# A change to a kernel

A Trainium2 kernel in raw Bass. Each change is traced through the code before it is run; then its result is given, and at the end why.

## The inputs

From the reference program:

~~~python
D_MODEL = 2048
BATCH = 1
SEQ = 256
DEPTH = 1
GMLP_CHUNK = 128
GMLP_GROUPS = 4
GMLP_GROUP_DIM = 128
GMLP_WIDTH = GMLP_GROUPS * GMLP_GROUP_DIM
DN_HEADS = 8
DN_HEAD_DIM = 128
DN_WIDTH = DN_HEADS * DN_HEAD_DIM
DN_CONV = 4
DN_CHUNK = 64
XA_HEADS = 4
XA_HEAD_DIM = 128
XA_WIDTH = XA_HEADS * XA_HEAD_DIM
N_MEM = 256
MIX_WIDTH = GMLP_WIDTH + DN_WIDTH + XA_WIDTH
EPS = 1e-6
SEG_WIDTHS = (GMLP_WIDTH, GMLP_WIDTH, GMLP_WIDTH,
              DN_WIDTH, DN_WIDTH, DN_WIDTH, DN_WIDTH, DN_HEADS, DN_HEADS,
              XA_WIDTH, XA_WIDTH)
IN_WIDTH = sum(SEG_WIDTHS)
SPLIT_POINTS = tuple(sum(SEG_WIDTHS[:i + 1]) for i in range(len(SEG_WIDTHS) - 1))
CHUNK = 64
Q_BLOCK = 2 * CHUNK
HEAD_DIM = 128
SB_HEADS = 8
FOX_HEADS = 8
SB_WIDTH = SB_HEADS * HEAD_DIM
FOX_WIDTH = FOX_HEADS * HEAD_DIM
IN_SPLITS = [SB_WIDTH, SB_WIDTH, SB_WIDTH,
             FOX_WIDTH, FOX_WIDTH, FOX_WIDTH,
             FOX_HEADS,
             D_MODEL, D_MODEL]
PEER_HEADS = 8
def setup_inputs(seed=0):
    out = dict(first_inputs(seed))
    for name, value in second_inputs(seed + 1).items():
        if name != "x":
            out[name + "_2"] = value
    return out
def setup_inputs(seed=0):
    import zlib
    import numpy as np
    out = dict(_drawn_inputs(seed))
    spreads = {}
    factors = {'mem_norm_g': 4.917,
     'norm_mix_gain_2': 2.681,
     'norm_final_gain_2': 7.358,
     'norm_ffn_gain_2': 4.768}
    for name, (base, spread) in spreads.items():
        noise = np.random.default_rng([zlib.crc32(name.encode()), seed]).standard_normal(out[name].shape)
        drawn = base * np.exp(spread * noise) if base else spread * noise
        out[name] = __import__('jax').numpy.asarray(drawn.astype(out[name].dtype))
    for name, factor in factors.items():
        out[name] = (out[name] * factor).astype(out[name].dtype)
    return out
~~~

## The kernel

This version passes the check below. Parts that the changes do not touch are left out, as marked.

~~~python
import concourse.bass as bass
from concourse import mybir
from concourse.alu_op_type import AluOpType as ALU
from contextlib import ExitStack
F32 = mybir.dt.float32
F32R = mybir.dt.float32r
U32 = mybir.dt.uint32
ACT = mybir.ActivationFunctionType
AX = mybir.AxisListType.X
P = 128
D = 2048
KT = D // P
S = 256
TT = S // P
EPS = 1e-6
SCALE = float(P) ** -0.5
# ... lines 17 to 19 left out
XA_HEADS = 4
GROUPS = 4
# ... lines 22 to 26 left out
RING = 4
# ... lines 28 to 30 left out
KV_UNITS, IN_UNITS, OUT_UNITS, IN2_UNITS, BR_UNITS = 8, 52, KT, 80, KT // 2 * 2
EXPERT_CHUNKS = 8
CHUNK_UNITS = 2 * KT
U_KV = 0
U_IN = U_KV + KV_UNITS
U_OUT = U_IN + IN_UNITS
# ... lines 37 to 43 left out
IDENT, ONES, TRI_LE, TRI_LT, TRI_GT, C64_LE, C64_GT, IOTA, LEVEL0 = range(9)
# ... lines 45 to 63 left out
class Chain:
# ... lines 65 to 71 left out
    def loop(self, start, end, per, body):
        base, s0 = self.n, self.steps
        with self.eng.Fori(start, end) as i:
            self.n = i * per + (base - start * per)
            body(i)
        assert self.steps - s0 == per, (self.steps - s0, per)
        self.n = base + (end - start) * per
def program(nc, ap, out, g_dram):
    ctx = ExitStack()
    with ctx:
        base = [16512]
        def at(name, shape, off, dt=F32):
            return nc.alloc_sbuf_tensor_at(name, shape, dt, offset=off)
# ... lines 85 to 91 left out
        K = 1024
# ... lines 93 to 95 left out
        X = at("X", [P, KT, S], take(16 * K))
        o_T = take(16 * K)
        T16 = at("T16", [P, KT, S], o_T)
        o_hi, o_lo = take(16 * K), take(16 * K)
# ... lines 100 to 107 left out
        rstd = at("rstd", [P, S], take(S * 4))
        o_A = base[0]
        A = lambda k: o_A + int(k * K)
        def c(n):
            return cst[:, n, :]
        ab_bias, a_log, f_bias, eps = small[:, 16:32], small[:, 32:40], small[:, 40:48], small[:, 9:10]
        ident = c(IDENT)
        ones = c(ONES)
        mixed = at("mixed", [P, KT, S], A(0))
        qkv = at("qkv", [P, 24, S], A(16))
        cq = at("cq", [P, XA_HEADS, S], A(40))
        gv = at("gv", [P, GROUPS, S], A(44))
        gz = at("gz", [P, GROUPS, S], A(48))
        mk = at("mk", [P, XA_HEADS, S], A(52))
        mvt = at("mvt", [P, TT, XA_HEADS, P], A(56))
        stage = at("stage", [P, 2, S + TAPS - 1], A(60))
        ycv = at("ycv", [P, 2, S], A(62.25))
        mem_in = at("mem_in", [P, KT, S], A(16))
        wab = at("wab", [P, KT, 24], A(44))
        mvf = at("mvf", [P, XA_HEADS, S], A(32))
        xa_p = at("xa_p", [P, 8, S], o_T)
# ... lines 129 to 137 stand in the diff
        ait = at("ait", [P, 16, P], o_lo + 8 * K)
        pt = at("pt", [P, 16, P], o_T)
        qt = at("qt", [P, 16, P], o_T + 8 * K)
        dec = at("dec", [P, 16, P], A(40))
        xt = at("xt", [P, 16, P], A(48))
        expr = at("expr", [P, 8, S], A(48))
        st = [at("st0", [P, 8, P], A(48)), at("st1", [P, 8, P], A(56))]
        vn = at("vn", [P, 8, P], A(52))
        odn = at("odn", [P, 8, S], o_lo)
        odn_sq = at("odn_sq", [P, 8, S], o_T)
# ... lines 148 to 151 left out
        nx = at("nx", [P, 16], sm)
        rs = at("rs", [P, 16], sm + 64)
        gbt = at("gbt", [P, TT, 2, 8], sm + 128)
        gcol = at("gcol", [P, TT, 2, 8], sm + 256)
        ecol = at("ecol", [P, TT, 2, 8], sm + 384)
        bex = at("bex", [P, TT, 8], sm + 512)
        gc8 = at("gc8", [8, S], sm + 640)
        bt8 = at("bt8", [8, S], sm + 640 + K)
        ab16 = at("ab16", [16, S], sm + 640)
# ... lines 161 to 168 stand in the diff
        qb = at("qb", [P, 8, S], A(8))
        kb = at("kb", [P, 8, S], A(16))
        vb2 = at("vb2", [P, 8, S], A(24))
        sga = at("sga", [P, KT, S], A(32))
        sgb = at("sgb", [P, KT, S], A(48))
        za = at("za", [P, 8, 384], o_hi)
        zb = at("zb", [P, 8, 384], o_hi + 12 * K)
        vtk = at("vtk", [P, 8, TT, P], o_hi + 24 * K)
        nfx = at("nfx", [P, 16], sm)
        rfx = at("rfx", [P, 16], sm + 64)
        fl = at("fl", [P, TT, 8], sm + 128)
        fcol = at("fcol", [P, TT, 8], sm + 192)
        f8 = at("f8", [8, S], sm + 128 + K)
        ft8 = at("ft8", [8, S], sm + 128 + K)
        cf8 = at("cf8", [8, S], sm + 128 + 2 * K)
        skt = at("skt", [P, 16, P], A(16))
        picks = at("picks", [P, TT, 3, P], A(24))
        sc = at("sc", [P, TT, 16, P], A(32))
# ... lines 187 to 207 left out
        banks = ctx.enter_context(nc.psum_tensor("banks", [P, 8, 512], F32))
        unit_ps = banks[:, 0:2, :]
        ps = banks[:, 2:8, :]
        psf = ps.rearrange("p b n -> p (b n)")
        ps_a = banks[:, 4:8, :].rearrange("p b n -> p (b n)")
        ps_b = banks[:, 0:4, :].rearrange("p b n -> p (b n)")
        raw_in = [sem(f"raw_in{r}") for r in range(RING)]
        hi_ready, lo_ready, pe_half = sem("hi_ready"), sem("lo_ready"), sem("pe_half")
        evac = [sem("evac0"), sem("evac1")]
        v_chain, a_chain = sem("v_chain"), sem("a_chain")
        cst_in, mem_ld, x_ld, ws_ld, sk_ld, out_st = (sem(n) for n in ("cst_in", "mem_ld", "x_ld", "ws_ld", "sk_ld", "out_st"))
        norm_sq, norm_sum, norm_std = (sem(n) for n in ("norm_sq", "norm_sum", "norm_std"))
        lin_src, lin_hi, lin_lo, lin_lo2 = sem("lin_src"), sem("lin_hi"), sem("lin_lo"), sem("lin_lo2")
        conv_y, conv_used = sem("conv_y"), sem("conv_used")
        signals = {}
        def sg(name):
            if name not in signals:
                signals[name] = sem(name)
            return signals[name]
# ... lines 227 to 239 left out
        def _(sp):
            sp.dma_start(mem_in[:], ap["mem"]).then_inc(mem_ld, 16)
            sp.dma_start(cst[:], ap["consts"]).then_inc(cst_in, 16)
            sp.dma_start(gains[:], ap["gains"]).then_inc(cst_in, 16)
            sp.dma_start(cw[:], ap["conv"]).then_inc(cst_in, 16)
            sp.dma_start(wab[:], ap["w_abf"]).then_inc(cst_in, 16)
            sp.dma_start(small[:, 0:1], ap["dn_g"]).then_inc(cst_in, 16)
            sp.dma_start(small[:, 1:9], ap["gmlp_ln"]).then_inc(cst_in, 16)
            sp.dma_start(small[:, 16:48], ap["head_rows"]).then_inc(cst_in, 16)
            sp.dma_start(X[:], ap["x"]).then_inc(x_ld, 16)
            def load(src, u0, i, j):
                lead = i * 8 + (2 * (u0 + j) - 6)
                if not (isinstance(lead, int) and lead <= 0):
                    sp.wait_ge(lo_ready, lead)
                n = i * RING + j
                sp.dma_start(raw[:, j, :, :].rearrange("p k m -> p (k m)"),
                             src[bass.ds(n, 1)].rearrange("a p n -> p (a n)")).then_inc(raw_in[j], 16)
            def stream(src, n, u0, first=0):
                with sp.Fori(first, n // RING) as i:
                    for j in range(RING):
                        load(src, u0, i, j)
# ... lines 261 to 272 stand in the diff
            stream(ap["w_out2"], OUT_UNITS, U_OUT2)
            sp.wait_ge(lin_lo2, 2 * 6)
            sp.dma_start(skt[:], ap["sub_keys"]).then_inc(sk_ld, 16)
            stream(ap["w_q"], OUT_UNITS, U_Q)
            stream(ap["w_exp"], EXPERT_CHUNKS * CHUNK_UNITS, U_EXP)
        @block.gpsimd
        def _(pool):
            def lower(n):
                with pool.Fori(0, n) as i:
                    for j in range(RING):
                        for h in range(2):
                            s = (2 * j + h) % 4
                            pool.wait_ge(hi_ready, i * 8 + (2 * j + h + 1))
                            pool.tensor_tensor(wlo[:, s, :, :], raw[:, j, h * HALF:(h + 1) * HALF, :],
                                               whi[:, s, :, :].bitcast(F32), ALU.subtract).then_inc(lo_ready, 1)
            lower(U_END // RING)
        @block.scalar
        def _(act):
            step = Chain(act, a_chain)
            def conv_unit(i, u0, d):
                j = d % RING
                act.wait_ge(raw_in[j], i * 16 + 16 * ((u0 + d) // RING + 1))
                for h in range(2):
                    lead = i * 8 + (2 * (u0 + d) + h - 3)
                    if not (isinstance(i, int) and lead <= 0):
                        act.wait_ge(pe_half, lead)
                    act.activation(whi[:, (2 * j + h) % 4, :, :], raw[:, j, h * HALF:(h + 1) * HALF, :],
                                   ACT.Copy).then_inc(hi_ready, 1)
            def segment(u0, n, body=None, first=False, after=None):
                def run(i):
                    for j in range(RING):
                        if u0 + j + 1 < U_END or not isinstance(i, int):
                            conv_unit(i, u0, j + 1)
                        if body:
                            body(i, j, u0)
                        if after and j in after:
                            after[j]()
                if after:
                    assert n == RING
                    return run(0)
                if first:
                    run(0)
                with act.Fori(1 if first else 0, n // RING) as i:
                    run(i)
            def into(dst, func):
                def body(i, j, u0):
                    act.wait_ge(pe_half, i * 8 + (2 * (u0 + j) + 2))
                    act.activation(dst[:, bass.ds(i * RING + j, 1), :], unit_ps[:, j % 2:j % 2 + 1, 0:S], func
                                   ).then_inc(evac[j % 2], 1)
                return body
            def wait_units(u):
                act.wait_ge(evac[0], u // 2)
                act.wait_ge(evac[1], u // 2)
            def norm_squares(n, src):
                for q in range(4):
                    act.activation(T16[:, 4 * q:4 * q + 4, :], src[:, 4 * q:4 * q + 4, :], ACT.Square).then_inc(norm_sq, 1)
            def residual_segment(n, u0):
                segment(u0, 8)
                for q in range(4):
                    act.wait_ge(evac[0], (u0 + 4 * q + 4) // 2)
                    act.wait_ge(evac[1], (u0 + 4 * q + 4) // 2)
                    act.activation(T16[:, 4 * q:4 * q + 4, :], X[:, 4 * q:4 * q + 4, :], ACT.Square).then_inc(norm_sq, 1)
# ... lines 335 to 338 left out
            def rsqrt_of(dst, sums, n):
                step(act.activation(dst, sums, ACT.Ln, scale=1.0 / n, bias=eps))
                return act.activation(dst, dst, ACT.Exp, scale=-0.5)
            def norm_root(n):
# ... lines 343 to 345 left out
                rsqrt_of(rstd[:], psf[:, 0:S], D).then_inc(norm_std, 1)
# ... lines 347 to 354 left out
            conv_unit(0, 0, 0)
# ... lines 356 to 362 left out
            act.wait_ge(sg("kv_done"), 1)
            upper([(lin_src, 4 + q + 1) for q in range(4)])
            segment(U_IN, 4)
            cz = mixed[:, 12:16, :]
            segment(U_IN + 4, 4, into(cz, ACT.Silu))
            segment(U_IN + 8, 4, into(gz, ACT.Silu))
            act.wait_ge(sg("ab_in"), 1)
            step(act.activation(splus[:], gbt[:, :, 0, :], ACT.Abs))
            step(act.activation(splus[:], splus[:], ACT.Exp, scale=-1.0))
# ... lines 372 to 418 stand in the diff
            for g in range(4):
                act.wait_ge(sg("inv_p0"), g + 1)
                act.activation(pt[:, 4 * g:4 * g + 4, :].rearrange("p a n -> p (a n)"), ps[:, g, :], ACT.Copy
                               ).then_inc(sg("inv_upd"), 1)
            with act.Fori(1, LEVELS) as lev:
                for g in range(4):
                    act.wait_ge(sg("inv_x"), lev * 4 + (g - 3))
# ... lines 426 to 428 left out
            act.activation(kcd[:].rearrange("p a n -> p (a n)"), psf[:, 0:2048], ACT.Copy, scale=-1.0).then_inc(sg("kcd"), 1)
            for cch in range(CHUNKS):
                cols = slice(cch * CHUNK, (cch + 1) * CHUNK)
                act.wait_ge(sg("o_out"), cch + 1)
                act.activation(odn_sq[:, :, cols], odn[:, :, cols], ACT.Square).then_inc(sg("odn_sq"), 1)
                act.wait_ge(sg("odn_ss"), cch + 1)
                rsqrt_of(odn_rs[:, :, cols], ps[:, 5, :].rearrange("p (h n) -> p h n", h=8), P).then_inc(sg("odn_rs"), 1)
            upper([(sg("mixed_done"), CHUNKS)] * 4, mixed)
            residual_segment(2, U_OUT)
# ... lines 438 to 442 left out
            segment(U_IN2, 16, into(sga, ACT.Sigmoid))
# ... lines 444 to 447 left out
            act.activation(fl[:], fl[:], ACT.Ln, bias=1.0).then_inc(sg("f_ln"), 1)
            segment(U_IN2 + 32, 48)
            for g in range(2):
# ... lines 451 to 453 left out
                act.activation(za_g[g], za_g[g], ACT.Ln, bias=1.0).then_inc(sg("sb_ln"), 1)
            for g in range(2):
                act.wait_ge(sg("sb_arg"), g + 1)
                act.activation(zb_g[g], zb_g[g], ACT.Exp).then_inc(sg("sb_exp"), 1)
            for g in range(2):
                act.wait_ge(sg("fx_max"), g + 1)
                for n in range(2 * GH):
                    src = za_g[g][:, n * P:(n + 1) * P] if n < GH else za_g[g][:, GH * P + (n - GH) * S:GH * P + (n - GH + 1) * S]
                    col = slice(2 * GH * g + n, 2 * GH * g + n + 1)
                    act.activation(src, src, ACT.Exp, bias=nfx[:, col], accum_out=rfx[:, col]).then_inc(sg("fx_exp"), 1)
# ... lines 464 to 492 left out
            def exp_gates():
                act.wait_ge(sg("gate_arg"), 1)
                g3 = picks[:, :, 2, :]
                act.activation(g3, g3, ACT.Exp).then_inc(sg("gate_exp"), 1)
            for kind, e in ORDER:
# ... lines 498 to 505 left out
                elif (kind, e) == ("up", 2):
                    done = 0
                    for q in range(3):
                        after = {}
# ... lines 510 to 537 left out
        def _(dve):
# ... lines 539 to 552 left out
            def lower_half(n, half, src=T16):
                for q in (2 * half, 2 * half + 1):
                    dve.wait_ge(lin_hi, 4 * n + q + 1)
                    dve.tensor_tensor(xlo[:, 4 * q:4 * q + 4, :], src[:, 4 * q:4 * q + 4, :],
                                      xhi[:, 4 * q:4 * q + 4, :].bitcast(F32), ALU.subtract).then_inc((lin_lo, lin_lo2)[half], 1)
# ... lines 558 to 560 left out
            def segment(u0, n, body):
                with dve.Fori(0, n // RING) as i:
                    for j in range(RING):
                        dve.wait_ge(pe_half, i * 8 + (2 * (u0 + j) + 2))
                        body(i, j).then_inc(evac[j % 2], 1)
            def blk(t, i, j):
                return t[:, bass.ds(i * RING + j, 1), :]
            def into(dst, scale=None):
                def body(i, j):
                    src = unit_ps[:, j % 2:j % 2 + 1, 0:S]
                    if scale is None:
                        return dve.tensor_copy(blk(dst, i, j), src)
                    return dve.tensor_scalar(blk(dst, i, j), src, scale, None, ALU.mult)
                return body
            def add_to_x(i, j):
                return dve.tensor_tensor(blk(X, i, j), unit_ps[:, j % 2:j % 2 + 1, 0:S], blk(X, i, j), ALU.add)
# ... lines 577 to 579 left out
            dve.tensor_tensor(wab_lo[:], wab[:], wab_hi[:].bitcast(F32), ALU.subtract).then_inc(sg("wab_lo"), 1)
            dve.memset(eps, EPS).then_inc(sg("eps_set"), 1)
            dve.wait_ge(mem_ld, 16)
            norm(0, mem_in, G_MEM, T16, 0)
            segment(U_KV, 4, into(mk))
            segment(U_KV + 4, 4, into(mvf))
            dve.wait_ge(evac[0], KV_UNITS // 2)
            dve.wait_ge(evac[1], KV_UNITS // 2)
            dve.wait_ge(x_ld, 16)
            dve.wait_ge(sg("mv_t"), 1)
            dve.tensor_copy(mvt[:].rearrange("p a h n -> p (a h n)"), psf[:, 1024:2048]).then_inc(sg("kv_done"), 1)
            norm(1, X, G_LN, T16, 1)
            segment(U_IN, 4, into(cq, SCALE))
            dve.wait_ge(sg("ab_mm"), 1)
            dve.tensor_copy(ab16[:], psf[0:16, 0:S]).then_inc(sg("ab_row"), 1)
# ... lines 595 to 604 stand in the diff
            dve.tensor_copy(gcol[:].rearrange("p a b h -> p (a b h)"), psf[:, 768:800]).then_inc(sg("gcol_in"), 1)
            dve.wait_ge(sg("ecol"), 1)
            step(dve.tensor_tensor(bex[:], gbt[:, :, 1, :], ecol[:, :, 0, :], ALU.mult))
            dve.wait_ge(sg("stage_zero"), 1)
            def conv(i):
                for j in range(RING):
                    s = stage[:, j % 2, :]
                    w = lambda k: cw[:, bass.ds(i * RING + j, 1), k:k + 1].rearrange("p a k -> p (a k)")
                    y = ycv[:, j % 2, :]
# ... lines 614 to 620 stand in the diff
                        ins = dve.scalar_tensor_tensor(y, s[:, k:k + S], w(k), y, ALU.mult, ALU.add)
                        if k < TAPS - 1:
# ... lines 623 to 664 stand in the diff
            for h in range(8):
                for t in range(TT):
                    dve.tensor_scalar(dec[:, 2 * h + t, :], ps_a[:, h * S + t * P:h * S + (t + 1) * P],
                                      gcol[:, t, 0, h:h + 1], 0.0, ALU.subtract, ALU.min).then_inc(sg("dec_arg"), 1)
            dve.wait_ge(sg("k_t"), 1)
            for t in range(TT):
                step(dve.tensor_tensor(v4(kbg)[:, :, t, :], pk[:, :, t, :], bex[:, t, :].unsqueeze(2).broadcast_to([P, 8, P]), ALU.mult))
                ins = dve.tensor_tensor(v4(kd)[:, :, t, :], pk[:, :, t, :], ecol[:, t, 1, :].unsqueeze(2).broadcast_to([P, 8, P]), ALU.mult)
# ... lines 673 to 677 left out
            step(dve.tensor_tensor(dec[:], dec[:], c(C64_LE).unsqueeze(1).broadcast_to([P, 16, P]), ALU.mult))
            dve.wait_ge(sg("kk"), 1)
            dve.tensor_tensor(f3(at_), ps_a, f3(dec), ALU.mult).then_inc(sg("kk_out"), 1)
            dve.wait_ge(sg("v_dt"), 1)
            for t in range(TT):
                ins = dve.tensor_tensor(v4(vb)[:, :, t, :], pk[:, :, t, :], gbt[:, t, 1, :].unsqueeze(2).broadcast_to([P, 8, P]), ALU.mult)
# ... lines 684 to 688 left out
            dve.tensor_tensor(f3(ait), ps_a, f3(dec), ALU.mult).then_inc(sg("qk_out"), 1)
# ... lines 690 to 697 left out
            for g in range(4):
                step(dve.tensor_tensor(flat4(at_, g), ps_b[:, g * 512:(g + 1) * 512], flat4(at_, g), ALU.mult))
                step(dve.tensor_tensor(four(dec, g), four(at_, g), c(LEVEL0).unsqueeze(1).broadcast_to([P, 4, P]), ALU.mult))
                dve.tensor_tensor(four(qt, g), ident.unsqueeze(1).broadcast_to([P, 4, P]), four(dec, g), ALU.subtract).then_inc(sg("inv_q0"), 1)
            dve.wait_ge(sg("inv_q0"), 4)
            for g in range(4):
                dve.tensor_tensor(four(dec, g), four(at_, g), c(LEVEL0 + 1).unsqueeze(1).broadcast_to([P, 4, P]), ALU.mult).then_inc(sg("inv_a"), 1)
            def level(lev, last=False):
# ... lines 706 to 710 left out
                for g in range(4):
                    dve.wait_ge(sg("inv_pq"), lev * 4 + (g - 3))
                    step(dve.tensor_tensor(flat4(pt, g), flat4(pt, g), pq(g)[0], ALU.subtract))
                    dve.tensor_tensor(flat4(qt, g), flat4(qt, g), pq(g)[1], ALU.subtract).then_inc(sg("inv_upd"), 1)
# ... lines 715 to 751 left out
            dve.tensor_tensor(fcol[:], psf[:, S:S + 16].rearrange("p (a n) -> p a n", a=TT),
                              f_bias.unsqueeze(1).broadcast_to([P, TT, 8]), ALU.add).then_inc(sg("f_in"), 1)
            dve.wait_ge(sg("f_ln"), 1)
            dve.scalar_tensor_tensor(fcol[:], fcol[:], 0.0, fl[:], ALU.min, ALU.subtract).then_inc(sg("f_col"), 1)
# ... lines 756 to 775 left out
            for g in range(2):
                dve.wait_ge(sg("sb_suffix"), g + 1)
                dve.tensor_tensor(zb_g[g], zb_g[g], at_banks[g][:, 0:SCORES], ALU.subtract).then_inc(sg("sb_arg"), 1)
# ... lines 779 to 789 left out
            for g in range(2):
# ... lines 791 to 800 left out
                dve.tensor_reduce(nfx[:, n + GH:n + 2 * GH], l1(fa), AX, ALU.max, negate=True).then_inc(sg("fx_max"), 1)
            for g in range(2):
# ... lines 803 to 807 left out
                dve.tensor_tensor(l1(fa), l1(fa), rfx[:, n + GH:n + 2 * GH].unsqueeze(2).broadcast_to([P, GH, S]), ALU.mult).then_inc(sg("fx_p"), 1)
# ... lines 809 to 815 left out
            with dve.Fori(0, BR_UNITS // 2) as i:
# ... lines 817 to 819 left out
                dve.tensor_tensor(ga, unit_ps[:, 0, :], ga, ALU.mult).then_inc(evac[0], 1)
                dve.wait_ge(pe_half, i * 4 + (2 * U_BR + 4))
                dve.tensor_tensor(gb, unit_ps[:, 1, :], gb, ALU.mult).then_inc(evac[1], 1)
                dve.wait_ge(evac[1], i + (U_BR // 2 + 1))
# ... lines 824 to 871 left out
            for t in range(TT):
# ... lines 873 to 875 left out
                dve.tensor_tensor(g3, g3, gs[:].unsqueeze(2).broadcast_to([P, 8, TOPK]), ALU.mult).then_inc(sg("picked"), 1)
                dve.wait_ge(sg("picked"), t + 1)
            dve.wait_ge(sg("picks_t"), 1)
            for a in range(3):
                dve.tensor_copy(sel[:, a, :].rearrange("p (t n) -> p t n", t=TT),
                                psf[:, 2048:3072].rearrange("p (t a n) -> p t a n", t=TT, a=4)[:, :, a, :]).then_inc(sg("sel"), 1)
            dve.wait_ge(sg("sel"), 3)
            def onehots(g16):
                for b8 in range(0, ONEHOTS, 8):
# ... lines 885 to 887 left out
                    dve.tensor_tensor(oh2[:, b8:b8 + 8, :], c(IOTA).unsqueeze(1).broadcast_to([P, 8, P]),
                                      row.unsqueeze(2).broadcast_to([P, 8, P]), ALU.is_equal).then_inc(sg("oh2"), 1)
# ... lines 890 to 895 left out
            def gate_quarter(e, q):
                upper, lower_ = gated(e)
                if q == 0:
                    u = first_unit("up", e)
                    dve.wait_ge(evac[0], (u + KT) // 2)
                    dve.wait_ge(evac[1], (u + KT) // 2)
# ... lines 902 to 912 left out
                dve.tensor_tensor(lower_[:, ks, :], h, upper[:, ks, :].bitcast(F32), ALU.subtract).then_inc(sg("hid_lo"), 1)
            for e in range(EXPERT_CHUNKS):
# ... lines 915 to 920 left out
                else:
                    for q in range(4):
                        gate_quarter(e + 1, q)
                        for j in range(4):
                            dve.wait_ge(pe_half, 2 * (u0 + 4 * q + j) + 2)
                            add_to_x(q, j).then_inc(evac[j % 2], 1)
            norm(5, X, G_OUT, T16, done=sg("result"))
        @block.tensor
        def _(pe):
            def mm(o, lhsT, rhs, start=True, stop=True, **k):
                return nc.tensor.matmul(o, lhsT, rhs, start=start, stop=stop, **k)
            def unit_body(u, j, hi, lo, par, paired=False, ready=None):
                s0 = (2 * j) % 4
                o = unit_ps[:, j % 2, :]
                if not (isinstance(par, int) and par == 0):
                    pe.wait_ge(evac[j % 2], par)
# ... lines 937 to 954 left out
            def segment(u0, n, paired=False, hi=xhi, lo=xlo, ready=None):
                first = int(ready is not None)
                for j in range(2 * first):
                    unit_body(u0, j, hi, lo, u0 // 2, paired, ready)
                with pe.Fori(first, n // 2) as i:
                    for j in range(2):
                        unit_body(i * 2 + u0, j, hi, lo, i + u0 // 2, paired)
# ... lines 962 to 973 left out
            def tr(o, i, idn=None):
                return nc.tensor.transpose(o, i, ident if idn is None else idn)
# ... lines 976 to 978 left out
            pe.wait_ge(evac[0], KV_UNITS // 2)
            pe.wait_ge(evac[1], KV_UNITS // 2)
            for t in range(TT):
                for h in range(XA_HEADS):
                    z = tr(psf[:, 1024 + (t * 4 + h) * P:1024 + (t * 4 + h + 1) * P], mvf[:, h, t * P:(t + 1) * P])
# ... lines 984 to 991 left out
            def by_token(rows, n, done):
                for t in range(TT):
                    z = tr(psf[:, S + t * n:S + (t + 1) * n], rows[:, t * P:(t + 1) * P], ident[0:n, 0:n])
                z.then_inc(done, 1)
            segment(U_IN, 4, ready=1)
            pe.wait_ge(sg("wab_lo"), 1)
            narrow(0, 16, sg("ab_mm"))
# ... lines 999 to 1007 stand in the diff
            for t in range(TT):
# ... lines 1009 to 1064 stand in the diff
                for t in range(TT):
                    o = psf[:, 1024 + (2 * g + t) * P:1024 + (2 * g + t + 1) * P]
# ... lines 1067 to 1079 stand in the diff
            pe.wait_ge(sg("exp_row"), 1)
            for n in range(16):
                kk = qkv[:, 8 + n // 2, (n % 2) * P:(n % 2 + 1) * P]
                z = mm(ps_a[:, n * P:(n + 1) * P], kk, kk)
            z.then_inc(sg("kk"), 1)
            pe.wait_ge(sg("kk_out"), 1)
            for n in range(16):
                sl = slice((n % 2) * P, (n % 2 + 1) * P)
                z = mm(ps_a[:, n * P:(n + 1) * P], qkv[:, 8 + n // 2, sl], qkv[:, n // 2, sl])
            z.then_inc(sg("qk"), 1)
            pe.wait_ge(sg("v_tok"), 1)
            rows(ps_b, bt8, sg("beta_bc"))
            for g in range(4):
                if g == 0:
                    pe.wait_ge(sg("inv_q0"), 4)
                for n in range(4 * g, 4 * g + 4):
                    z = tr(ps[:, g, (n % 4) * P:(n % 4 + 1) * P], qt[:, n, :])
                z.then_inc(sg("inv_p0"), 1)
            pe.wait_ge(sg("inv_upd"), 4)
            with pe.Fori(1, LEVELS) as lev:
# ... lines 1100 to 1119 left out
            def out_sums(cch):
# ... lines 1121 to 1123 left out
                mm(ps[:, 5, :], ones, odn_sq[:, :, cch * CHUNK:(cch + 1) * CHUNK]).then_inc(sg("odn_ss"), 1)
# ... lines 1125 to 1161 left out
            mm(psf[0:8, 1024 + P:1024 + S], fcol[:, 1, :], c(TRI_LE), False, True).then_inc(sg("cumf_mm"), 1)
            segment(U_IN2 + 48, 32)
            def wait_units(u):
                pe.wait_ge(evac[0], u // 2)
                pe.wait_ge(evac[1], u // 2)
# ... lines 1167 to 1241 left out
            def transpose_picks():
                pe.wait_ge(sg("picked"), TT)
# ... lines 1244 to 1275 left out
def kernel(**inputs):
# ... lines 1277 to 1279 left out
    def units(w):
        k, n = w.shape
        return w.reshape(k // P, P, n // P, P).transpose(2, 1, 0, 3).reshape(n // P, P, k)
# ... lines 1283 to 1287 left out
    w = x["w_in"][0]
    cuts = np.cumsum([0, 512, 512, 512, 1024, 1024, 1024, 1024, 8, 8, 512, 512])
    seg = lambda i: w[:, cuts[i]:cuts[i + 1]]
    u, v, z, dq, dk, dv, dz, da, db, cq, cz = (seg(i) for i in range(11))
    w2 = x["w_in_2"][0]
    cuts2 = np.cumsum([0] + [1024] * 6 + [8, 2048, 2048])
    qa, ka, va, qb, kb, vb, fl, ga, gb = (w2[:, cuts2[i]:cuts2[i + 1]] for i in range(9))
    br = np.stack([x["w_branch_a_2"][0], x["w_branch_b_2"][0]])
    br = br.reshape(2, KT // 2, P, KT // 2, 2, P).transpose(3, 0, 2, 4, 1, 5).reshape(BR_UNITS, P, D)
    up = units(x["expert_u_2"][0].T).reshape(EXPERT_CHUNKS, KT, P, D)
    down = x["expert_v_2"][0].reshape(EXPERT_CHUNKS, KT, P, KT, P).transpose(0, 3, 2, 1, 4).reshape(EXPERT_CHUNKS, KT, P, D)
    small = np.stack([x["dn_dt_bias"][0], np.zeros(8, np.float32), x["dn_a_log"][0], x["b_forget_2"][0]])
    arrays = {
# ... lines 1301 to 1303 left out
        "gains": np.stack([column(x[n].reshape(-1)) for n in
                           ("mem_norm_g", "ln_g", "final_g", "norm_mix_gain_2", "norm_ffn_gain_2", "norm_final_gain_2")], 1),
        "conv": x["conv_w"][0].reshape(TAPS, 24, P).transpose(2, 1, 0),
        "w_abf": np.concatenate([da, db, fl], 1).reshape(KT, P, 24).transpose(1, 0, 2),
        "head_rows": np.broadcast_to(small.reshape(1, 32), (P, 32)),
        "dn_g": x["dn_norm_g"][0].reshape(P, 1),
        "gmlp_ln": np.concatenate([column(x["gmlp_ln_g"][0]), column(x["gmlp_ln_b"][0])], 1),
        "ws": x["gmlp_ws"][0].transpose(2, 0, 1),
# ... lines 1312 to 1318 stand in the diff
        "w_out2": units(x["w_out_2"][0]),
        "w_q": units(x["w_query_2"][0]),
        "w_exp": np.concatenate([(up if kind == "up" else down)[e] for kind, e in ORDER]),
    }
    arrays = {k: np.ascontiguousarray(v) for k, v in arrays.items()}
    nc = bacc.Bacc("TRN2", target_bir_lowering=False, num_devices=1)
    ap = {k: nc.dram_tensor(f"in_{k}", v.shape, mybir.dt.from_np(v.dtype), kind="ExternalInput").ap() for k, v in arrays.items()}
# ... lines 1326 to 1331 left out
~~~

## The check

Each version is built for the chip and then run in the instruction-level simulator with its race detector on. The run must end, and the outputs must be finite and agree with the reference within bounds. A version can fail by a data race, a semaphore race, a deadlock, NaN or inf, wrong values, a read of memory that it has not written, or a refusal by the build. The simulator fills memory that was never written with NaN and refuses most reads of bytes that still belong to an earlier tile. The race detector takes semaphore waits and drains, with what follows from them, as order. Queue order serves between TensorE's matmuls and transposes, except in the row-tile case below; on another engine it does not order a compute instruction's write after an earlier compute instruction's read, whatever the distance. It also counts as data races, when nothing orders them, two engines on one PSUM bank and 32-partition quadrant, reads included; two matmuls from different row tiles of one tiling mode into one bank and quadrant; and two Pool instructions in which different Q7 cores both read or both write the same 16 partitions, the cores being counted from each operand's start partition. A wait on an engine's compute instruction covers its earlier compute instructions. Most reads of SBUF or PSUM bytes last written under another tensor's name are refused, padding included.

## Change 1, to the kernel above

~~~diff
--- before.py
+++ after.py
@@ -129,9 +129,9 @@
         xa_pt = at("xa_pt", [P, XA_HEADS, TT, S], o_T + 8 * K)
         vt = at("vt", [P, GROUPS, TT, P], o_T)
         vsq = at("vsq", [P, GROUPS, S], o_T + 4 * K)
-        wst = at("wst", [P, GROUPS, P], A(60))
-        bs_row = at("bs_row", [1, GROUPS * P], A(62))
-        mean = at("mean", [P, S], o_T + 12 * K)
+        mean = at("mean", [P, S], o_T + 8 * K)
+        wst = at("wst", [P, GROUPS, P], o_T + 10 * K)
+        bs_row = at("bs_row", [1, GROUPS * P], o_T + 12 * K)
         kbg = at("kbg", [P, 16, P], o_hi)
         kd = at("kd", [P, 16, P], o_hi + 8 * K)
         at_ = at("at_", [P, 16, P], o_lo)
@@ -161,8 +161,8 @@
         egl = at("egl", [P, 8, CHUNKS], sm + 640 + 2 * K)
         splus = at("splus", [P, TT, 8], sm + 768 + 2 * K)
         decay = at("decay", [P, 8], sm + 832 + 2 * K)
-        qk_sq = [at("k_sq", [P, 8, S], o_lo), at("q_sq", [P, 8, S], o_hi)]
-        qk_rs = [at("k_rs", [P, 8, S], o_lo + 8 * K), at("q_rs", [P, 8, S], o_hi + 8 * K)]
+        qk_sq = at("qk_sq", [P, 8, S], o_T)
+        qk_rs = at("qk_rs", [P, 8, S], o_T + 8 * K)
         qa = at("qa", [P, 8, S], o_T)
         ka = at("ka", [P, 8, S], o_T + 8 * K)
         va = at("va", [P, 8, S], A(0))
@@ -261,12 +261,13 @@
             for i in range(KV_UNITS // RING):
                 for j in range(RING):
                     load(ap["w_kv"], U_KV, i, j)
-            stream(ap["w_in"], IN_UNITS, U_IN)
+            stream(ap["w_in"], 24, U_IN)
+            sp.wait_ge(sg("xa_out"), 1)
+            sp.dma_start(wst[:], ap["ws"]).then_inc(ws_ld, 16)
+            sp.dma_start(bs_row[:], ap["bs"]).then_inc(ws_ld, 16)
+            stream(ap["w_in"], IN_UNITS, U_IN, 24 // RING)
             for j in range(RING):
                 load(ap["w_out"], U_OUT, 0, j)
-            sp.wait_ge(conv_used, 24)
-            sp.dma_start(wst[:], ap["ws"]).then_inc(ws_ld, 16)
-            sp.dma_start(bs_row[:], ap["bs"]).then_inc(ws_ld, 16)
             stream(ap["w_out"], OUT_UNITS, U_OUT, 1)
             stream(ap["w_in2"], IN2_UNITS, U_IN2)
             stream(ap["w_br"], BR_UNITS, U_BR)
@@ -372,47 +373,47 @@
             step(act.activation(splus[:], splus[:], ACT.Ln, bias=1.0))
             act.activation(decay[:], a_log, ACT.Exp).then_inc(sg("softplus"), 1)
             act.activation(gbt[:, :, 1, :], gbt[:, :, 1, :], ACT.Sigmoid).then_inc(sg("beta"), 1)
-            segment(U_IN + 12, 8, into(mixed[:, 4:12, :], ACT.Silu))
-            act.wait_ge(sg("gcol_in"), 1)
-            act.activation(ecol[:], gcol[:], ACT.Exp).then_inc(sg("ecol"), 1)
-            segment(U_IN + 20, 4, into(mixed[:, 0:4, :], ACT.Gelu_apprx_tanh))
-            segment(U_IN + 24, 4, into(gv, ACT.Gelu_apprx_tanh))
-            def conv_quad(i):
-                for j in range(RING):
-                    conv_unit(i, U_IN + 28, j + 1)
-                    if not (isinstance(i, int) and j == 0):
-                        act.wait_ge(conv_y, i * 4 + j)
-                        act.activation(qkv[:, bass.ds(i * RING + (j - 1), 1), :], ycv[:, (j + 1) % 2:(j + 1) % 2 + 1, :], ACT.Silu
-                                       ).then_inc(conv_used, 1)
-            conv_quad(0)
-            with act.Fori(1, 6) as i:
-                conv_quad(i)
-            act.wait_ge(conv_y, 24)
-            act.activation(qkv[:, 23, :], ycv[:, 1, :], ACT.Silu).then_inc(conv_used, 1)
-            wait_units(U_OUT)
-            for w in range(2):
-                act.activation(qk_sq[w][:], qkv[:, 8 - 8 * w:16 - 8 * w, :], ACT.Square).then_inc(sg("qk_sq"), 1)
-            def qk_ln(r):
-                act.wait_ge(sg("qk_ss"), r + 1)
-                act.activation(qk_rs[r // 2][:, 4 * (r % 2):4 * (r % 2) + 4, :].rearrange("p h n -> p (h n)"),
-                               unit_ps.rearrange("p b n -> p (b n)"), ACT.Ln, bias=eps).then_inc(sg("qk_ln"), 1)
-            def qk_exp(w):
-                act.wait_ge(sg("qk_ln"), 2 * w + 2)
-                act.activation(qk_rs[w][:], qk_rs[w][:], ACT.Exp, scale=-0.5).then_inc(sg("qk_rs"), 1)
             act.wait_ge(sg("xa_max"), 1)
             for n in range(8):
                 act.activation(xa_p[:, n, :], psf[:, 1024 + n * S:1024 + (n + 1) * S], ACT.Exp, bias=nx[:, n:n + 1],
                                accum_out=rs[:, n:n + 1]).then_inc(sg("xa_exp"), 1)
-            qk_ln(0)
-            qk_ln(1)
-            qk_exp(0)
+            segment(U_IN + 12, 4, into(mixed[:, 0:4, :], ACT.Gelu_apprx_tanh))
+            segment(U_IN + 16, 4, into(gv, ACT.Gelu_apprx_tanh))
+            segment(U_IN + 20, 4, into(mixed[:, 4:8, :], ACT.Silu))
             act.wait_ge(sg("ln_centred"), 1)
             act.activation(vsq[:], gv[:], ACT.Square).then_inc(sg("ln_sq"), 1)
-            qk_ln(2)
-            act.wait_ge(sg("ln_sqsum"), 1)
-            rsqrt_of(rstd[:], psf[:, 1536:1536 + S], GROUPS * P).then_inc(sg("ln_std"), 1)
-            qk_ln(3)
-            qk_exp(1)
+            segment(U_IN + 24, 4, into(mixed[:, 8:12, :], ACT.Silu))
+            act.wait_ge(sg("gcol_in"), 1)
+            act.activation(ecol[:], gcol[:], ACT.Exp).then_inc(sg("ecol"), 1)
+            def layer_std():
+                act.wait_ge(sg("ln_sqsum"), 1)
+                rsqrt_of(rstd[:], psf[:, 1536:1536 + S], GROUPS * P).then_inc(sg("ln_std"), 1)
+            def head_squares(w):
+                if w == 0:
+                    act.wait_ge(sg("sgu"), 1)
+                act.activation(qk_sq[:], qkv[:, 8 * w:8 * w + 8, :], ACT.Square).then_inc(sg("qk_sq"), 1)
+            def head_norms(w):
+                act.wait_ge(sg("qk_ss"), w + 1)
+                if w:
+                    act.wait_ge(sg("qk_scaled"), w)
+                rsqrt_of(qk_rs[:].rearrange("p h n -> p (h n)"), ps_a, 1).then_inc(sg("qk_rs"), 1)
+            def conv_quad(i, after={}):
+                for j in range(RING):
+                    conv_unit(i, U_IN + 28, j + 1)
+                    if i or j:
+                        act.wait_ge(conv_y, i * 4 + j)
+                        act.activation(qkv[:, bass.ds(i * RING + (j - 1), 1), :], ycv[:, (j + 1) % 2:(j + 1) % 2 + 1, :], ACT.Silu
+                                       ).then_inc(conv_used, 1)
+                    if j in after:
+                        after[j]()
+            conv_quad(0, {1: layer_std})
+            conv_quad(1)
+            conv_quad(2)
+            conv_quad(3, {1: lambda: head_squares(0)})
+            conv_quad(4, {1: lambda: head_norms(0), 2: lambda: head_squares(1)})
+            conv_quad(5, {2: lambda: head_norms(1)})
+            act.wait_ge(conv_y, 24)
+            act.activation(qkv[:, 23, :], ycv[:, 1, :], ACT.Silu).then_inc(conv_used, 1)
             act.wait_ge(sg("dec_arg"), 16)
             act.activation(expr[:].rearrange("p h n -> p (h n)"), ps_a, ACT.Exp).then_inc(sg("exp_row"), 1)
             act.activation(dec[:], dec[:], ACT.Exp).then_inc(sg("dec_exp"), 1)
@@ -595,10 +596,27 @@
             dve.wait_ge(sg("ab_t"), 1)
             dve.tensor_tensor(gbt[:].rearrange("p a b h -> p a (b h)"), psf[:, S:S + 32].rearrange("p (a n) -> p a n", a=TT),
                               ab_bias.unsqueeze(1).broadcast_to([P, TT, 16]), ALU.add).then_inc(sg("ab_in"), 1)
+            f3 = lambda t: t[:].rearrange("p a n -> p (a n)")
+            sc4 = psf[:, 1024:3072].rearrange("p (n m) -> p n m", m=S)
+            dve.wait_ge(sg("xa_scores"), 1)
+            dve.tensor_reduce(nx[:, 0:8], sc4, AX, ALU.max, negate=True).then_inc(sg("xa_max"), 1)
             dve.wait_ge(sg("softplus"), 1)
             g_ = gbt[:, :, 0, :]
             step(dve.scalar_tensor_tensor(g_, g_, 0.0, splus[:], ALU.max, ALU.add))
             dve.scalar_tensor_tensor(g_, g_, -1.0, decay[:].unsqueeze(1).broadcast_to([P, TT, 8]), ALU.mult, ALU.mult).then_inc(sg("g_col"), 1)
+            dve.wait_ge(sg("xa_exp"), 8)
+            step(dve.reciprocal(rs[:, 0:8], rs[:, 0:8]))
+            dve.tensor_tensor(xa_p[:], xa_p[:], rs[:, 0:8].unsqueeze(2).broadcast_to([P, 8, S]), ALU.mult).then_inc(sg("xa_norm"), 1)
+            dve.wait_ge(sg("xa_pt_mm"), 1)
+            dve.tensor_copy(xa_pt[:].rearrange("p h a n -> p (h a n)"), psf[:, 1024:3072]).then_inc(sg("xa_pt"), 1)
+            dve.wait_ge(sg("xa_out"), 1)
+            dve.tensor_tensor(mixed[:, 12:16, :].rearrange("p h n -> p (h n)"), psf[:, 0:1024],
+                              mixed[:, 12:16, :].rearrange("p h n -> p (h n)"), ALU.mult).then_inc(sg("xa_done"), 1)
+            dve.wait_ge(sg("ln_sum"), 1)
+            step(dve.tensor_scalar(mean[:], psf[:, 1024:1024 + S], 1.0 / (GROUPS * P), None, ALU.mult))
+            dve.tensor_tensor(gv[:], gv[:], mean[:].unsqueeze(1).broadcast_to([P, GROUPS, S]), ALU.subtract).then_inc(sg("ln_centred"), 1)
+            dve.wait_ge(ws_ld, 32)
+            dve.tensor_tensor(wst[:], wst[:], c(TRI_LE).unsqueeze(1).broadcast_to([P, GROUPS, P]), ALU.mult).then_inc(sg("ws_masked"), 1)
             dve.wait_ge(sg("gsum_mm"), 1)
             step(dve.tensor_copy(gc8[:], psf[0:8, 512:512 + S]))
             step(dve.tensor_copy(bt8[:], psf[0:8, 256:512]))
@@ -614,7 +632,7 @@
                     dve.wait_ge(pe_half, i * 8 + (2 * (U_IN + 28 + j) + 2))
                     dve.tensor_copy(s[:, TAPS - 1:], unit_ps[:, j % 2, 0:S]).then_inc(evac[j % 2], 1)
                     dve.wait_ge(evac[j % 2], i * 2 + ((U_IN + 28) // 2 + j // 2 + 1))
-                    if j >= 2 or not isinstance(i, int):
+                    if j >= 2 or i:
                         dve.wait_ge(conv_used, i * 4 + (j - 1))
                     step(dve.tensor_scalar(y, s[:, 0:S], w(0), None, ALU.mult))
                     for k in range(1, TAPS):
@@ -623,42 +641,30 @@
                             step(ins)
                         else:
                             ins.then_inc(conv_y, 1)
+            def scale_heads(w):
+                t = qkv[:, 8 * w:8 * w + 8, :]
+                dve.wait_ge(sg("qk_rs"), w + 1)
+                dve.scalar_tensor_tensor(t, qk_rs[:], (SCALE, 1.0)[w], t, ALU.mult, ALU.mult).then_inc(sg("qk_scaled"), 1)
             conv(0)
-            step.loop(1, 6, 12, conv)
-            f3 = lambda t: t[:].rearrange("p a n -> p (a n)")
-            sc4 = psf[:, 1024:3072].rearrange("p (n m) -> p n m", m=S)
-            dve.wait_ge(sg("xa_scores"), 1)
-            dve.tensor_reduce(nx[:, 0:8], sc4, AX, ALU.max, negate=True).then_inc(sg("xa_max"), 1)
-            dve.wait_ge(sg("xa_exp"), 8)
-            step(dve.reciprocal(rs[:, 0:8], rs[:, 0:8]))
-            dve.tensor_tensor(xa_p[:], xa_p[:], rs[:, 0:8].unsqueeze(2).broadcast_to([P, 8, S]), ALU.mult).then_inc(sg("xa_norm"), 1)
-            dve.wait_ge(sg("xa_pt_mm"), 1)
-            dve.tensor_copy(xa_pt[:].rearrange("p h a n -> p (h a n)"), psf[:, 1024:3072]).then_inc(sg("xa_pt"), 1)
-            dve.wait_ge(sg("xa_out"), 1)
-            step(dve.tensor_tensor(mixed[:, 12:16, :].rearrange("p h n -> p (h n)"), psf[:, 0:1024],
-                                   mixed[:, 12:16, :].rearrange("p h n -> p (h n)"), ALU.mult))
-            dve.wait_ge(sg("ln_sum"), 1)
-            step(dve.tensor_scalar(mean[:], psf[:, 1024:1024 + S], 1.0 / (GROUPS * P), None, ALU.mult))
-            dve.tensor_tensor(gv[:], gv[:], mean[:].unsqueeze(1).broadcast_to([P, GROUPS, S]), ALU.subtract).then_inc(sg("ln_centred"), 1)
-            kq = [qkv[:, 8 - 8 * w:16 - 8 * w, :] for w in range(2)]
-            dve.wait_ge(sg("qk_rs"), 1)
-            dve.tensor_tensor(kq[0], kq[0], qk_rs[0][:], ALU.mult).then_inc(sg("qk_scaled"), 1)
-            dve.wait_ge(ws_ld, 32)
-            dve.tensor_tensor(wst[:], wst[:], c(TRI_LE).unsqueeze(1).broadcast_to([P, GROUPS, P]), ALU.mult).then_inc(sg("ws_masked"), 1)
             dve.wait_ge(sg("ln_std"), 1)
             step(dve.tensor_tensor(gv[:], gv[:], rstd[:].unsqueeze(1).broadcast_to([P, GROUPS, S]), ALU.mult))
             for g in range(GROUPS):
                 ins = dve.tensor_scalar(gv[:, g, :], gv[:, g, :], small[:, 1 + g:2 + g], small[:, 5 + g:6 + g], ALU.mult, ALU.add)
             ins.then_inc(sg("ln_out"), 1)
-            dve.wait_ge(sg("qk_rs"), 2)
-            dve.scalar_tensor_tensor(kq[1], qk_rs[1][:], SCALE, kq[1], ALU.mult, ALU.mult).then_inc(sg("qk_scaled"), 1)
+            conv(1)
             dve.wait_ge(sg("v_t"), 1)
             dve.tensor_copy(vt[:].rearrange("p g a n -> p (g a n)"), psf[:, 2048:3072]).then_inc(sg("v_tc"), 1)
+            conv(2)
             dve.wait_ge(sg("sgu"), 1)
             oa = mixed[:, 0:4, :].rearrange("p g n -> p (g n)")
             dve.tensor_tensor(oa, psf[:, 1024:2048], oa, ALU.mult).then_inc(sg("gmlp_out"), 1)
             dve.wait_ge(sg("gmlp_out"), 1)
             step(dve.tensor_tensor(oa, oa, gz[:].rearrange("p g n -> p (g n)"), ALU.mult))
+            conv(3)
+            conv(4)
+            scale_heads(0)
+            conv(5)
+            scale_heads(1)
             v4 = lambda t: t[:].rearrange("p (h a) n -> p h a n", a=2)
             pk = ps_b.rearrange("p (h a n) -> p h a n", h=8, a=2)
             dve.wait_ge(sg("row_bc"), 1)
@@ -999,9 +1005,38 @@
             segment(U_IN + 4, 4)
             pe.wait_ge(sg("ab_row"), 1)
             by_token(ab16, 16, sg("ab_t"))
-            segment(U_IN + 8, 12)
+            pe.wait_ge(sg("kv_done"), 1)
+            pe.wait_ge(evac[0], U_IN // 2 + 2)
+            pe.wait_ge(evac[1], U_IN // 2 + 2)
+            for h in range(XA_HEADS):
+                for t in range(TT):
+                    n = 2 * h + t
+                    z = mm(psf[:, 1024 + n * S:1024 + (n + 1) * S], cq[:, h, t * P:(t + 1) * P], mk[:, h, :])
+            z.then_inc(sg("xa_scores"), 1)
+            segment(U_IN + 8, 8)
+            pe.wait_ge(sg("xa_norm"), 1)
+            for h in range(XA_HEADS):
+                for m in range(TT):
+                    for t in range(TT):
+                        z = tr(psf[:, 1024 + (2 * h + m) * S + t * P:1024 + (2 * h + m) * S + (t + 1) * P],
+                               xa_p[:, 2 * h + t, m * P:(m + 1) * P])
+            z.then_inc(sg("xa_pt_mm"), 1)
+            segment(U_IN + 16, 4)
+            pe.wait_ge(sg("xa_pt"), 1)
+            pe.wait_ge(sg("ab_in"), 1)
+            for h in range(XA_HEADS):
+                for m in range(TT):
+                    z = mm(psf[:, h * S:(h + 1) * S], mvt[:, m, h, :], xa_pt[:, h, m, :], m == 0, m == TT - 1)
+            z.then_inc(sg("xa_out"), 1)
+            segment(U_IN + 20, 4)
+            pe.wait_ge(evac[0], (U_IN + 20) // 2)
+            pe.wait_ge(evac[1], (U_IN + 20) // 2)
+            for g in range(GROUPS):
+                z = mm(psf[:, 1024:1024 + S], ones, gv[:, g, :], g == 0, g == GROUPS - 1)
+            z.then_inc(sg("ln_sum"), 1)
             pe.wait_ge(sg("g_col"), 1)
             pe.wait_ge(sg("beta"), 1)
+            pe.wait_ge(sg("xa_done"), 1)
             for t in range(TT):
                 mm(psf[0:8, 512 + t * P:512 + (t + 1) * P], gbt[:, t, 0, :], c(C64_LE))
                 mm(psf[0:8, 256 + t * P:256 + (t + 1) * P], gbt[:, t, 1, :], ident)
@@ -1009,56 +1044,18 @@
                 for x, m in enumerate((C64_LE, C64_GT)):
                     z = mm(psf[:, 768 + (2 * t + x) * 8:768 + (2 * t + x + 1) * 8], c(m), gbt[:, t, 0, :])
             z.then_inc(sg("gsum_mm"), 1)
-            segment(U_IN + 20, 32)
-            def qk_ss(r):
-                pe.wait_ge(sg("qk_sq"), r // 2 + 1)
-                if r:
-                    pe.wait_ge(sg("qk_ln"), r)
-                for h in range(4):
-                    z = mm(ps_b[:, h * S:(h + 1) * S], ones, qk_sq[r // 2][:, 4 * (r % 2) + h, :])
-                z.then_inc(sg("qk_ss"), 1)
-            pe.wait_ge(evac[0], (U_IN + IN_UNITS) // 2)
-            pe.wait_ge(evac[1], (U_IN + IN_UNITS) // 2)
-            pe.wait_ge(sg("kv_done"), 1)
-            for h in range(XA_HEADS):
-                for t in range(TT):
-                    n = 2 * h + t
-                    z = mm(psf[:, 1024 + n * S:1024 + (n + 1) * S], cq[:, h, t * P:(t + 1) * P], mk[:, h, :])
-            z.then_inc(sg("xa_scores"), 1)
-            qk_ss(0)
-            pe.wait_ge(sg("xa_norm"), 1)
-            for h in range(XA_HEADS):
-                for m in range(TT):
-                    for t in range(TT):
-                        z = tr(psf[:, 1024 + (2 * h + m) * S + t * P:1024 + (2 * h + m) * S + (t + 1) * P],
-                               xa_p[:, 2 * h + t, m * P:(m + 1) * P])
-            z.then_inc(sg("xa_pt_mm"), 1)
-            qk_ss(1)
-            pe.wait_ge(sg("xa_pt"), 1)
-            for h in range(XA_HEADS):
-                for m in range(TT):
-                    z = mm(psf[:, h * S:(h + 1) * S], mvt[:, m, h, :], xa_pt[:, h, m, :], m == 0, m == TT - 1)
-            z.then_inc(sg("xa_out"), 1)
-            for g in range(GROUPS):
-                z = mm(psf[:, 1024:1024 + S], ones, gv[:, g, :], g == 0, g == GROUPS - 1)
-            z.then_inc(sg("ln_sum"), 1)
-            qk_ss(2)
+            segment(U_IN + 24, 4)
             pe.wait_ge(sg("ln_sq"), 1)
             for g in range(GROUPS):
                 z = mm(psf[:, 1536:1536 + S], ones, vsq[:, g, :], g == 0, g == GROUPS - 1)
             z.then_inc(sg("ln_sqsum"), 1)
-            qk_ss(3)
+            segment(U_IN + 28, 8)
             pe.wait_ge(sg("ln_out"), 1)
             for g in range(GROUPS):
                 for t in range(TT):
                     z = tr(psf[:, 2048 + (2 * g + t) * P:2048 + (2 * g + t + 1) * P], gv[:, g, t * P:(t + 1) * P])
             z.then_inc(sg("v_t"), 1)
-            pe.wait_ge(sg("qk_ln"), 4)
-            pe.wait_ge(sg("gcol_in"), 1)
-            pe.wait_ge(sg("qk_scaled"), 2)
-            for n in range(16):
-                z = tr(ps_b[:, n * P:(n + 1) * P], qkv[:, 8 + n // 2, (n % 2) * P:(n % 2 + 1) * P])
-            z.then_inc(sg("k_t"), 1)
+            segment(U_IN + 36, 4)
             pe.wait_ge(sg("v_tc"), 1)
             pe.wait_ge(sg("ws_masked"), 1)
             for g in range(GROUPS):
@@ -1067,13 +1064,32 @@
                     mm(o, vt[:, g, t, :], wst[:, g, :], True, False)
                     z = mm(o, ones[0:1, :], bs_row[0:1, g * P:(g + 1) * P], False, True)
             z.then_inc(sg("sgu"), 1)
+            def head_sums(w):
+                pe.wait_ge(sg("qk_sq"), w + 1)
+                for h in range(8):
+                    z = mm(ps_a[:, h * S:(h + 1) * S], ones, qk_sq[:, h, :])
+                z.then_inc(sg("qk_ss"), 1)
+            segment(U_IN + 40, 4)
+            pe.wait_ge(sg("gmlp_out"), 1)
+            head_sums(0)
+            segment(U_IN + 44, 4)
+            pe.wait_ge(sg("qk_rs"), 1)
+            head_sums(1)
+            segment(U_IN + 48, 4)
+            pe.wait_ge(evac[0], U_OUT // 2)
+            pe.wait_ge(evac[1], U_OUT // 2)
+            pe.wait_ge(sg("qk_scaled"), 2)
+            for n in range(16):
+                z = tr(ps_b[:, n * P:(n + 1) * P], qkv[:, 8 + n // 2, (n % 2) * P:(n % 2 + 1) * P])
+            z.then_inc(sg("k_t"), 1)
             def rows(dst, src, done):
                 for h in range(8):
                     z = mm(dst[:, h * S:(h + 1) * S], ident[0:8, h:h + 1].to_broadcast([8, P]), src[:, :])
                 z.then_inc(done, 1)
-            pe.wait_ge(sg("gmlp_out"), 1)
+            pe.wait_ge(sg("gcol_in"), 1)
             rows(ps_a, gc8, sg("row_bc"))
             pe.wait_ge(sg("k_tok"), 1)
+            pe.wait_ge(conv_used, 24)
             for n in range(16):
                 z = tr(ps_b[:, n * P:(n + 1) * P], qkv[:, 16 + n // 2, (n % 2) * P:(n % 2 + 1) * P])
             z.then_inc(sg("v_dt"), 1)
@@ -1312,7 +1328,7 @@
         "bs": x["gmlp_bs"][0].reshape(1, GROUPS * P),
         "sub_keys": x["sub_keys_2"][0].reshape(16, P, P).transpose(2, 0, 1),
         "w_kv": units(x["w_mem_kv"][0]),
-        "w_in": units(np.concatenate([cq, cz, z, dz, u, v, dq, dk, dv], 1)),
+        "w_in": units(np.concatenate([cq, cz, z, u, v, dz, dq, dk, dv], 1)),
         "w_out": units(x["w_out"][0]),
         "w_in2": units(np.concatenate([ga, gb, qa, ka, va, qb, kb, vb], 1)),
         "w_br": br,
~~~

### Trace

1. Hunks in order.
- Allocation: `mean` moves to `o_T + 8K` (1 KiB), `wst` to `o_T + 10K` (2 KiB), `bs_row` to `o_T + 12K` (2 KiB). All three lie inside `xa_pt` (`o_T + 8K` to `+16K`).
- `qk_sq` and `qk_rs` become single tiles at `o_T` and `o_T + 8K`, 8 KiB each.
- SP: `w_in` streams 24 units, waits `xa_out`, loads `wst` and `bs_row` (`ws_ld`), streams the rest from trip 6; the `conv_used >= 24` wait goes.
- ACT: `xa_exp` moves before unit `U_IN+12`; new segment order; `layer_std`, `head_squares`, `head_norms` run inside unrolled `conv_quad`; `wait_units(U_OUT)` goes.
- DVE: cross-attention, `mean`, `ws_masked` move before the `gsum_mm` wait; new `xa_done`.
- DVE `conv`: condition `j >= 2 or i`.
- DVE: `conv` unrolled, `ln_out`, `v_tc`, `gmlp_out`, `scale_heads` interleaved.
- PE: attention, `ln_sum`, `ln_sqsum`, `v_t`, `sgu` interleaved with segments.
- PE: `head_sums` into `ps_a`, `k_t` after unit 60, new `conv_used >= 24` wait.
- Host: `w_in` order `cq, cz, z, u, v, dz, dq, dk, dv`.

2. Constants. `U_IN = 8`, `U_OUT = 60`. `psf` starts at bank 2: columns 0:512 bank 2, 512:1024 bank 3, 1024:1536 bank 4, 1536:2048 bank 5, 2048:3072 banks 6 and 7. `ps_a` is banks 4 to 7, `ps_b` banks 0 to 3. Host order gives u at `U_IN+12`, v at `+16`, dz at `+20` to `+27`; ACT's segments write `mixed[0:4]`, `gv`, `mixed[4:8]`, `mixed[8:12]` in that order. These agree.

3. Do `xa_p` and `xa_pt`, both inside `T16`'s bytes, overwrite `T16` while it is still read? `norm(1, X, G_LN, T16, 1)` fills `T16`; `lower_half` reads it into `xlo`, and the PE segments read `xhi` and `xlo`. ACT writes `xa_p` after `xa_max`, which DVE issues after `xa_scores`, after PE's `segment(U_IN, 4, ready=1)`. The `ready` waits are left out; on the printed lines, no later reader of `T16` appears.

4. Does the SP wait deadlock? SP loads units 8 to 31, then waits `xa_out`. PE issues `xa_out` after `segment(U_IN + 16, 4)`, units 24 to 27. ACT converts one unit ahead, so unit 28 at most is needed. The chain: `xa_scores`, `xa_max`, `xa_exp` (ACT after `ab_in`, `softplus`), `xa_norm`, transposes after units 16 to 23, `xa_pt`, `xa_out`. DVE's `g_col` needs `softplus`, behind the `xa_scores` wait and `xa_max`. ACT's segment `U_IN+12` follows `xa_exp`, which needs nothing past `xa_scores`. No cycle. After `xa_out`, SP loads unit 32, which ACT needs in `segment(U_IN + 20, 4)` at j=3.

5. Is `ab_t` (bank 2) in conflict with scores? Scores write banks 4 to 7. `kv_done` orders them after the `mvt` copy from banks 4 and 5. `xa_out` writes banks 2 and 3 after `pe.wait_ge(sg("ab_in"), 1)`, which covers the DVE read of `ab_t` and of `ab16`. The transposes wait `xa_norm`, which follows `xa_exp >= 8`. Closed.

6. Writes into `xa_pt`'s bytes. The DMAs wait `xa_out`, the last PE reader. `mean` follows DVE's waits on `xa_out` and `ln_sum`. `mean` ends at `+9K`, `wst` spans `+10K` to `+12K`, `bs_row` `+12K` to `+14K`: disjoint. `vsq` (`+4K` to `+8K`, over `xa_p`) is written after `ln_centred`, far behind the transposes. `ln_sum` writes bank 4 after PE waited `xa_pt`, the DVE copy out of banks 4 to 7. `gv` is ready: evac at 14 each covers 28 units.

7. `gsum_mm` writes banks 2 and 3 after `xa_done`, the DVE read of `psf[:, 0:1024]`. `mixed[12:16]` was written by ACT at units 12 to 15, before `xa_exp`, which DVE waited on. `ln_sqsum` writes bank 5 after `ln_sq`; DVE's `mean` read was bank 4 and precedes `ln_centred`. ACT order: `ln_sq`, segment `U_IN+24`, `gcol_in`. DVE: `ln_centred`, `ws_ld`, `gsum_mm`, `gcol_in`. PE issues `gsum_mm` before segment `U_IN+24`. No cycle.

8. The conv loop against the interleaved work. ACT `conv_quad(0)`: j=0 converts unit 37; j=1 converts 38, waits `conv_y >= 1`, then `layer_std` waits `ln_sqsum`, issued by PE before unit 36. DVE `conv(0)` j=2 waits `conv_used >= 1`, j=3 `>= 2`; both arrive. `rstd` was last read by DVE's norm long before. `ln_out` follows; PE waits it after unit 43, while DVE does `conv(1)` (units 40 to 43) after `ln_out`. `v_t` writes banks 6 and 7; ACT's bank 5 read precedes via `ln_std`. DVE `v_tc` writes `vt` (`o_T` to `+4K`), then `conv(2)`. PE: units 44 to 47, `sgu` into banks 4 and 5. Closed.

9. `head_squares(0)` at `conv_quad(3)` j=1, after Silu of `qkv[12]`. It reads `qkv[0:8]`, written by ACT's own Silu. The last, `qkv[7]`, is at `conv_quad(2)` j=0. Is the read ordered? `conv_y >= 10` at i=2, j=2 comes from DVE unit 9, which waited `conv_used >= 8`. Closed by that chain. It writes `qk_sq` over `vt` and `vsq` after `sgu`. `sgu` needs units 44 to 47 only; ACT had converted them.

10. `head_sums(0)` runs after units 48 to 51 and `gmlp_out`, so banks 4 and 5 are free; `v_tc` freed banks 6 and 7. Unit 51 is converted at `conv_quad(3)` j=2, after `head_squares(0)`. `head_norms(0)` at i=4, j=1 writes `qk_rs` over `mean`, `wst`, `bs_row`, ordered by `sgu` and `qk_ss`. `head_squares(1)` at i=4, j=2 overwrites `qk_sq` after `qk_ss >= 1`. It reads `qkv[8:16]`; `qkv[15]` is `conv_used` 16, written at i=4, j=0. At j=2 ACT waits `conv_y >= 18`, unit 17, i=4, j=1, whose wait is `conv_used >= 16`. Ordered exactly.

11. `head_sums(1)` waits `qk_rs >= 1`, after units 52 to 55 (55 converted at i=4, j=2). `scale_heads(0)` follows `conv(4)`, whose j=3 needs `conv_used >= 18`, given at i=4, j=2. It writes `qkv[0:8]` after ACT's Square read, through `qk_rs`. `head_norms(1)` at i=5, j=2 waits `qk_ss >= 2` and `qk_scaled >= 1`. Before it ACT waits `conv_y >= 22`, unit 57, converted at i=5, j=0. Units 58 and 59 are converted at j=1 and j=2 before `head_norms(1)`. DVE j=3 waits `conv_used >= 22`, given at j=2. No cycle. w=0 is q with `SCALE`, w=1 is k with 1.0, and `n = 1` keeps `Ln(sum + eps)`.

12. Tail. `k_t` writes banks 0 to 3 after evac at 30 each and `qk_scaled >= 2`. `gcol_in` and the bank 2 and 3 copies precede those DVE increments. `k_t` reads `qkv[8:16]`, scaled. `rows(ps_a, ...)` follows `qk_scaled >= 2`, hence `qk_rs >= 2`, the last ACT read of `ps_a`. `kbg` and `kd` go into `o_hi` after `row_bc` and `k_t`, behind all units reading `xhi`. `pt` and `qt` over `qk_sq` and `qk_rs` come after `inv_p0` and `beta_bc`. `dec` covers `cq` and `gv`, both read earlier; `expr` over `gz` follows `dec_arg`, after the stepped `gz` read. `v_dt` gains `conv_used >= 24`.

13. Semaphores and build. One new semaphore, `xa_done`; `qk_ln` goes. `qk_rs`, `qk_sq`, `qk_ss` increments are each ordered behind the earlier consumer. In the changed part, `step` counts come from straight code. `if i or j` sees Python integers only.

14. No fault was found. The riskiest new access is `head_squares(1)` reading `qkv[15]` with no direct wait, closed by `dve.wait_ge(conv_used, i * 4 + (j - 1))` at 16 behind `conv_y >= 18`. The forecast is a pass.

Verdict before the run: it passes the check (chance of passing: 72 in 100).

### Result

The version passed the check.

## Why change 1 passed

A near version failed with a data race:

~~~text
RaceCondition: Single-core race (core 0)
READ(qkv_64) without proper synchronization with prior op WRITE(qkv_64) which is Activation instruction #213, but this READ is only synchronized with Activation instructions through #210.
Prior Instruction I-1159 : ACT Activation wait:S[conv_y]>=23 out=[dt.float32@qkv_64_set+5632:[[6144, 128], [1, 256]]] in=[dt.float32@ycv_71_set:[[512, 128], [1, 256]], 0, 1, 0] func=ActivationFunctionType.Silu  update:S[conv_used]++1
[cut]
~~~

From that version to this one:

~~~diff
--- before.py
+++ after.py
@@ -1090,4 +1090,5 @@
             rows(ps_a, gc8, sg("row_bc"))
             pe.wait_ge(sg("k_tok"), 1)
+            pe.wait_ge(conv_used, 24)
             for n in range(16):
                 z = tr(ps_b[:, n * P:(n + 1) * P], qkv[:, 16 + n // 2, (n % 2) * P:(n % 2 + 1) * P])
~~~

The easiest place to break was the v transposes, `tr(ps_b[:, n * P:(n + 1) * P], qkv[:, 16 + n // 2, ...])`. They read `qkv[16:24]`, which ACT's Silu writes. The deciding rule comes from the check: a read on another engine needs semaphore waits or drains, with what follows from them, behind its write, and a wait on an engine's compute instruction covers that engine's earlier compute instructions.

In the old code, ACT issued `qk_sq` after the last Silu and PE waited on `qk_ln` at 4, so all 24 writes were covered. The change moves `head_norms(1)` into `conv_quad(5, {2: ...})`, directly after the Silu of `qkv[21]`. PE's waits on `qk_scaled` at 2 and evac at 30 reach no later ACT instruction, so `qkv[22]` and `qkv[23]` are left open.

The message matches this. The prior write waits `conv_y >= 23`, which is i=5, j=3, and writes at offset 5632 = 22 × 256, so `qkv[22]`. It is Activation #213, while the reader is ordered only through #210. The three steps fit two `conv_unit` copies followed by the Silu, which makes #210 likely the Exp that increments `qk_rs` to 2. The reader is cut from the message and is likely the transpose at n = 12.

`pe.wait_ge(conv_used, 24)` waits on the Silu of `qkv[23]` and covers both writes. The chip was not run.

The trace in hindsight. Step 12 held the deciding line, "`v_dt` gains `conv_used >= 24`", but only named it. It did not show that `qkv[22]` and `qkv[23]` are written after `head_norms(1)`. Step 14 ranked the `qkv[15]` read as riskiest; that chain recounts correctly, at 16 behind `conv_y >= 18`.

Step 9 recounts correctly: the tenth `conv_y` comes from DVE's i=2, j=1, which waited `conv_used >= 8`. At least two statements of the trace are false, and these do not change the verdict. Step 1 puts `k_t` after unit 60, but `segment(U_IN + 48, 4)` ends at unit 59. Step 4 says that `xa_exp` needs nothing past `xa_scores`, but ACT first runs `segment(U_IN + 8, 4, into(gz, ACT.Silu))`, which waits for units 16 to 19, and PE issues those after `xa_scores`. On the printed lines those units do not wait on `xa_exp`, so no cycle forms.

Step 3 rested on the left-out `ready` waits. Step 12's `kbg`, `kd` and `pt` orderings rested partly on left-out lines. The pass settles these for the simulator.

To carry over. When a signalling instruction moves from after a producer loop into its last trips, list the writes that now follow it on that engine. Check that every reader that relied on the signal is still ordered behind those writes, by its own wait, a chain of waits or an explicit drain.
